# A change to a kernel

A Trainium2 kernel in Tile for eight cores. Each change is traced through the code before it is run; then its result is given, and at the end why.

## The reference

~~~python
import jax, jax.numpy as jnp
from jax import lax
import numpy as np
D_MODEL = 1024
BATCH = 1
SEQ = 1024
DEPTH = 1
MEM_LEN = 256
GLA_HEADS = 4
GLA_DK = 64
GLA_DV = 128
GLA_RANK = 16
GLA_TAU = 16.0
GLA_CHUNK = 64
GLA_QK = GLA_HEADS * GLA_DK
GLA_V = GLA_HEADS * GLA_DV
FOX_HEADS = 4
FOX_HD = 128
FOX_W = FOX_HEADS * FOX_HD
FOX_BLOCK = 128
MEM_HEADS = 4
MEM_HD = 128
MEM_W = MEM_HEADS * MEM_HD
N_BRANCH = 3
BRANCH_W = 512
D_FF = -(-8 * D_MODEL // (3 * 256)) * 256
EPS = 1e-6
IN_SIZES = (GLA_QK, GLA_QK, GLA_V, GLA_V, GLA_RANK,
            FOX_W, FOX_W, FOX_W, FOX_HEADS,
            MEM_W,
            N_BRANCH * D_MODEL)
IN_WIDTH = sum(IN_SIZES)
IN_OFFSETS = tuple(int(o) for o in np.cumsum(IN_SIZES)[:-1])
kernel_name = "hybrid_gla_fox_mem_parallel_trunk"
def _rmsnorm(x, g):
    xf = x.astype(jnp.float32)
    y = xf * lax.rsqrt(jnp.mean(xf * xf, axis=-1, keepdims=True) + EPS)
    return (y * g.astype(jnp.float32)).astype(x.dtype)
def _heads(t, n):
    b, s, w = t.shape
    return t.reshape(b, s, n, w // n).transpose(0, 2, 1, 3)
def _merge(t):
    b, h, s, d = t.shape
    return t.transpose(0, 2, 1, 3).reshape(b, s, h * d)
def _gla(q, k, v, log_a):
    out_dtype = v.dtype
    b, h, s, dk = q.shape
    dv = v.shape[-1]
    c = GLA_CHUNK
    n = s // c
    qc = (q.astype(jnp.float32) * (GLA_DK ** -0.5)).reshape(b, h, n, c, dk)
    kc = k.astype(jnp.float32).reshape(b, h, n, c, dk)
    vc = v.astype(jnp.float32).reshape(b, h, n, c, dv)
    cum = jnp.cumsum(log_a.astype(jnp.float32).reshape(b, h, n, c, dk), axis=-2)
    cum_last = cum[..., -1:, :]
    q_in = qc * jnp.exp(cum)
    k_in = kc * jnp.exp(-cum)
    k_out = kc * jnp.exp(cum_last - cum)
    tril = jnp.tril(jnp.ones((c, c), dtype=bool))
    attn = jnp.where(tril, jnp.einsum('bhncd,bhnsd->bhncs', q_in, k_in), 0.0)
    o_intra = jnp.einsum('bhncs,bhnsv->bhncv', attn, vc)
    chunk_state = jnp.einsum('bhncd,bhncv->bhndv', k_out, vc)
    decay = jnp.exp(cum_last[..., 0, :])
    def step(state, inp):
        d, cs = inp
        return d[..., None] * state + cs, state
    _, s_in = lax.scan(step, jnp.zeros((b, h, dk, dv), jnp.float32),
                       (jnp.moveaxis(decay, 2, 0), jnp.moveaxis(chunk_state, 2, 0)))
    s_in = jnp.moveaxis(s_in, 0, 2)
    o_inter = jnp.einsum('bhncd,bhndv->bhncv', q_in, s_in)
    return (o_intra + o_inter).reshape(b, h, s, dv).astype(out_dtype)
def _fox(q, k, v, log_f):
    b, h, s, hd = q.shape
    nb = s // FOX_BLOCK
    scale = hd ** -0.5
    cum = jnp.cumsum(log_f, axis=-1)
    qb = jnp.moveaxis(q.reshape(b, h, nb, FOX_BLOCK, hd), 2, 0)
    cb = jnp.moveaxis(cum.reshape(b, h, nb, FOX_BLOCK), 2, 0)
    starts = jnp.arange(nb, dtype=jnp.int32) * FOX_BLOCK
    kpos = jnp.arange(s, dtype=jnp.int32)
    def block(args):
        q_i, c_i, i0 = args
        logits = (jnp.einsum('bhqd,bhkd->bhqk', q_i, k).astype(jnp.float32) * scale
                  + c_i[..., None] - cum[:, :, None, :])
        qpos = i0 + jnp.arange(FOX_BLOCK, dtype=jnp.int32)
        mask = kpos[None, :] <= qpos[:, None]
        p = jax.nn.softmax(jnp.where(mask, logits, -jnp.inf), axis=-1)
        return jnp.einsum('bhqk,bhkd->bhqd', p.astype(v.dtype), v)
    out = lax.map(block, (qb, cb, starts))
    return jnp.moveaxis(out, 0, 2).reshape(b, h, s, hd)
def _cross(q, k, v):
    logits = jnp.einsum('bhqd,bhkd->bhqk', q, k).astype(jnp.float32) * (q.shape[-1] ** -0.5)
    p = jax.nn.softmax(logits, axis=-1)
    return jnp.einsum('bhqk,bhkd->bhqd', p.astype(v.dtype), v)
def setup_float32(seed: int = 0) -> dict:
    key = jax.random.key(0)
    ks = jax.random.split(key, 24)
    L, D = DEPTH, D_MODEL
    def nrm(k, shape, scale):
        return jax.random.normal(k, shape, jnp.float32) * scale
    def gain(k, shape):
        return 1.0 + 0.02 * jax.random.normal(k, shape, jnp.float32)
    return {
        "x": nrm(ks[0], (BATCH, SEQ, D), 1.0),
        "mem": nrm(ks[1], (BATCH, MEM_LEN, D), 1.0),
        "g_mix": gain(ks[2], (L, D)),
        "w_in": nrm(ks[3], (L, D, IN_WIDTH), D ** -0.5),
        "w_gla_a2": nrm(ks[4], (L, GLA_RANK, GLA_QK), GLA_RANK ** -0.5),
        "b_gla_a": nrm(ks[5], (L, GLA_QK), 0.1),
        "g_gla_out": gain(ks[6], (L, GLA_V)),
        "b_fox_f": nrm(ks[7], (L, FOX_HEADS), 0.1),
        "g_fox_q": gain(ks[8], (L, FOX_HD)),
        "g_fox_k": gain(ks[9], (L, FOX_HD)),
        "g_mem": gain(ks[10], (L, D)),
        "w_mem_kv": nrm(ks[11], (L, D, 2 * MEM_W), D ** -0.5),
        "g_mem_q": gain(ks[12], (L, MEM_HD)),
        "g_mem_k": gain(ks[13], (L, MEM_HD)),
        "b_gate": nrm(ks[14], (L, N_BRANCH * D), 0.1),
        "w_branch": nrm(ks[15], (L, N_BRANCH, BRANCH_W, D), BRANCH_W ** -0.5),
        "w_out": nrm(ks[16], (L, D, D), D ** -0.5),
        "g_ffn": gain(ks[17], (L, D)),
        "w_ffn_gate": nrm(ks[18], (L, D, D_FF), D ** -0.5),
        "w_ffn_up": nrm(ks[19], (L, D, D_FF), D ** -0.5),
        "w_ffn_down": nrm(ks[20], (L, D_FF, D), D_FF ** -0.5),
    }
def reference_float32(x, mem, g_mix, w_in, w_gla_a2, b_gla_a, g_gla_out, b_fox_f, g_fox_q, g_fox_k,
              g_mem, w_mem_kv, g_mem_q, g_mem_k, b_gate, w_branch, w_out,
              g_ffn, w_ffn_gate, w_ffn_up, w_ffn_down):
    for l in range(DEPTH):
        h = _rmsnorm(x, g_mix[l])
        proj = h @ w_in[l]
        (gq, gk, gv, gg, ga1, fq, fk, fv, ff, mq, bg) = jnp.split(proj, IN_OFFSETS, axis=-1)
        log_a = jax.nn.log_sigmoid((ga1 @ w_gla_a2[l] + b_gla_a[l]).astype(jnp.float32)) / GLA_TAU
        o_gla = _gla(_heads(gq, GLA_HEADS), _heads(gk, GLA_HEADS), _heads(gv, GLA_HEADS),
                     _heads(log_a, GLA_HEADS))
        o_gla = _rmsnorm(o_gla, g_gla_out[l].reshape(GLA_HEADS, 1, GLA_DV))
        y_gla = _merge(o_gla) * jax.nn.silu(gg)
        log_f = jax.nn.log_sigmoid((ff + b_fox_f[l]).astype(jnp.float32)).transpose(0, 2, 1)
        o_fox = _fox(_rmsnorm(_heads(fq, FOX_HEADS), g_fox_q[l]),
                     _rmsnorm(_heads(fk, FOX_HEADS), g_fox_k[l]),
                     _heads(fv, FOX_HEADS), log_f)
        y_fox = _merge(o_fox)
        mkv = _rmsnorm(mem, g_mem[l]) @ w_mem_kv[l]
        mk, mv = jnp.split(mkv, 2, axis=-1)
        o_mem = _cross(_rmsnorm(_heads(mq, MEM_HEADS), g_mem_q[l]),
                       _rmsnorm(_heads(mk, MEM_HEADS), g_mem_k[l]),
                       _heads(mv, MEM_HEADS))
        y_mem = _merge(o_mem)
        gates = jax.nn.sigmoid(bg + b_gate[l])
        merged = None
        for i, y_b in enumerate((y_gla, y_fox, y_mem)):
            term = gates[..., i * D_MODEL:(i + 1) * D_MODEL] * (y_b @ w_branch[l, i])
            merged = term if merged is None else merged + term
        x = x + merged @ w_out[l]
        h2 = _rmsnorm(x, g_ffn[l])
        x = x + (jax.nn.silu(h2 @ w_ffn_gate[l]) * (h2 @ w_ffn_up[l])) @ w_ffn_down[l]
    return x
_drawn_inputs = setup_float32
def setup_float32(seed=0):
    import zlib
    import numpy as np
    out = dict(_drawn_inputs(seed))
    spreads = {}
    factors = {'g_mix': 3.068,
     'b_gla_a': 3.701,
     'g_gla_out': 8.0,
     'b_fox_f': 5.207,
     'g_fox_q': 8.0,
     'g_fox_k': 8.0,
     'g_mem': 8.0,
     'g_mem_q': 8.0,
     'g_mem_k': 8.0,
     'b_gate': 3.035,
     'g_ffn': 11.713}
    for name, (base, spread) in spreads.items():
        noise = np.random.default_rng([zlib.crc32(name.encode()), seed]).standard_normal(out[name].shape)
        drawn = base * np.exp(spread * noise) if base else spread * noise
        out[name] = __import__('jax').numpy.asarray(drawn.astype(out[name].dtype))
    for name, factor in factors.items():
        out[name] = (out[name] * factor).astype(out[name].dtype)
    return out
def setup_inputs():
    return {k: jnp.asarray(v).astype(jnp.bfloat16) for k, v in setup_float32(0).items()}
def reference(**inputs):
    out = reference_float32(**{k: v.astype(jnp.float32) for k, v in inputs.items()})
    return jax.tree.map(lambda v: v.astype(jnp.bfloat16), out)
~~~

## The kernel

This version passes the check below. Parts that the changes do not touch are left out, as marked.

~~~python
from contextlib import ExitStack
import numpy as np
import concourse.bass as bass
from concourse import mybir
from concourse.kernels.custom_comms.operand import get_peer_info
from concourse.libnrt import PhysicalAddress, logical_to_physical_core_id
F32 = mybir.dt.float32
BF = mybir.dt.bfloat16
ACT = mybir.ActivationFunctionType
ALU = mybir.AluOpType
AX = mybir.AxisListType
D = 1024
RG = [list(range(8))]
HD = 128
EPS = 1e-6
NEG = -1.0e30
HEADC = ("core_a", "core_b")
ALLC = ("core_a", "core_b", "hbm")
GQ, GK, GV, GG, GA, FQ, FK, FV, FF_, MQ, BG = 0, 256, 512, 1024, 1536, 1552, 2064, 2576, 3088, 3092, 3604
DFF = 2816
HID = DFF // 8
WPIPE = 3
def input_shard_spec():
    return {
        "w_gla_a2": (None, None, HEADC),
        "b_gla_a": (None, HEADC),
        "g_gla_out": (None, HEADC),
        "b_fox_f": (None, HEADC),
        "w_branch": (None, None, None, ALLC),
        "w_ffn_gate": (None, None, ALLC),
        "w_ffn_up": (None, None, ALLC),
    }
def peer(arm, rank):
    base = arm.logical - arm.logical % 8
    pa = PhysicalAddress.from_phys(logical_to_physical_core_id(base + rank, arm.node_id_4), node_id=arm.node_id_4)
    i = get_peer_info(arm.pa, pa)
    return dict(pid=i.peer_pid, routing_id=i.peer_routing_id, dma_engine_mask=i.peer_dma_mask)
def kernel(tc, ins, outs):
# ... lines 39 to 70 left out
    ):
        def bank(tag, bufs):
            def f(shape=(128, 512)):
                return ps.tile(list(shape), F32, name=tag, tag=tag, bufs=bufs)
            return f
        mm_ps, fx_ps, sm_ps, gp_ps = bank("mm", 2), bank("fx", 2), bank("sm", 1), bank("gp", 1)
        def swap_halves(dst, src, ns):
            with tc.collective(replica_groups=RG, shared_outs=[dst], sems=1, alternate_barrier_sems=True) as cc:
                (recv,) = cc.sems
                for arm in tc.SwitchCoreId([mybir.EngineType.Pool], n=128):
                    cc.remote_dma(dst, src, remote_sem=recv, **peer(arm, arm.logical % 8 ^ 1))
                cc.wait_inc(recv, 16, acquire=[dst], expected_ns=ns)
        def tp_ps(shape=(128, 1024)):
            return ps.tile(list(shape), BF, name="tp", tag="tp", bufs=2)
        def warm(n, after):
            t = gp_ps()
            with tc.issue_after(after.ins):
                for _ in range(n):
                    nc.tensor.matmul(t[:], lhsT=idb, rhs=hT2[:, 0, 0, :], start=True, stop=True)
        k32 = pp.tile([128, 516], F32, name="k32")
        kbf = pp.tile([128, 384], BF, name="kbf")
# ... lines 92 to 94 left out
        idb, mqk, m01 = (kbf[:, n * 128:(n + 1) * 128] for n in range(3))
        ones32 = pp.tile([128, 128], F32, name="ones32")
        nc.gpsimd.memset(ones32[:], 1.0)
        oneb = pp.tile([128, 128], BF, name="oneb")
        nc.gpsimd.memset(oneb[:], 1.0)
        epsb = pp.tile([128, 1], F32, name="epsb")
        nc.gpsimd.memset(epsb[:], EPS)
        def rsqrt_act(dst, src):
            nc.scalar.activation(dst, src, ACT.Ln, bias=epsb[:])
            nc.scalar.activation(dst, dst, ACT.Exp, scale=-0.5)
        def rsqrt_dve(pool, dst, src):
            n = src.shape[1]
            xe = pool.tile([128, n], F32, name="nr_x", tag="nr_x", bufs=2)
            xh = pool.tile([128, n], F32, name="nr_h", tag="nr_h", bufs=2)
            t = pool.tile([128, n], F32, name="nr_t", tag="nr_t", bufs=2)
            I32 = mybir.dt.int32
            nc.vector.tensor_scalar(xe[:], src, EPS, None, ALU.add)
            nc.vector.tensor_scalar(xh[:], src, EPS, -0.5, ALU.add, ALU.mult)
            nc.vector.tensor_scalar(t[:].bitcast(I32), xe[:].bitcast(I32), 1, None, ALU.arith_shift_right)
            nc.vector.tensor_scalar(dst.bitcast(I32), t[:].bitcast(I32), -1.0, float(0x5F3759DF), ALU.mult, ALU.add)
            for _ in range(2):
                nc.vector.tensor_tensor(t[:], dst, dst, ALU.mult)
                nc.vector.tensor_tensor(t[:], t[:], xh[:], ALU.mult)
                nc.vector.scalar_tensor_tensor(dst, t[:], 1.5, dst, ALU.add, ALU.mult)
        wprev = []
        def wload(dst, src):
            d = nc.sync.dma_start(dst, src)
            wprev.append(d)
            if len(wprev) > WPIPE:
                tc.add_manual_dep(
                    d.ins, wprev[-1 - WPIPE].ins.name,
                    mybir.DependencyInfo(mybir.DependencyClass.Sync, mybir.DependencyReason.DATA),
                    reason="bound the loads in flight",
                )
            return d
        hT2 = pp.tile([128, 2, 8, 512], BF, name="hT")
        hT = hT2[:, 0]
        wgu = pp.tile([128, 2, 8, HID], BF, name="wgu")
        wg = pp.tile([128, 8, 384], BF, name="wg")
        wb = pp.tile([128, 12, 128], BF, name="wb")
        vecs = pp.tile([128, 32], F32, name="vecs")
        gqk = pp.tile([128, 2], F32, name="gqk")
        hbg = pp.tile([128, 3], F32, name="hbg")
        ms = pp.tile([128, 10], F32, name="ms")
        rs = pp.tile([128, 10], F32, name="rs")
        rsbc = pp.tile([128, 1024], BF, name="rsbc")
        late = ExitStack()
        with tc.sbuf_pool(name="yp", bufs=1, reuse_waits="tile") as yp, \
             tc.sbuf_pool(name="x2", bufs=1, reuse_waits="tile") as x2:
          with tc.sbuf_pool(name="x1", bufs=1, side="right") as xp:
            def xload(src, eng):
                t = xp.tile([128, D], BF, name="xt", tag="xt", bufs=6)
                eng.dma_start(t[:], src)
                return t
            xt_own = [xload(x[bass.ds(p * 512 + j * 128, 128), :], nc.sync) for j in range(4)]
            vrow = yp.tile([32, 128], BF, name="vrow")
            vmix = yp.tile([8, 128], BF, name="vmix")
            nc.scalar.dma_start(vmix[:], ins["g_mix"][0].rearrange("(k p) -> k p", p=128))
            bff_b = yp.tile([128, 1], BF, name="bff_b")
            nc.scalar.dma_start(bff_b[:], ins["b_fox_f"][:, :].to_broadcast([128, 1]))
            bff = yp.tile([128, 1], F32, name="bff")
# ... lines 156 to 161 left out
            wa2 = yp.tile([17, 64], BF, name="wa2")
            nc.gpsimd.dma_start(wa2[0:16, :], ins["w_gla_a2"][0])
            nc.gpsimd.dma_start(wa2[16:17, :], ins["b_gla_a"][:, :])
            whd = xp.tile([128, 8, 913], BF, name="whd")
            wsrc = w_in.rearrange("(k p) f -> p k f", p=128)
            def load_head(dst, off, n, mul):
                with nc.allow_non_contiguous_dma(reason="one forget-gate column"):
                    wload(whd[:, :, dst:dst + n], wsrc[:, :, bass.ds(h * mul + off, n)])
# ... lines 170 to 184 left out
            mvalid = yp.tile([128, 1], F32, name="mvalid")
            nc.sync.dma_start(mvalid[:], t32[:, bass.ds(p + 514, 1)])
            xt_mem = [xload(mem[j * 128:(j + 1) * 128, :], nc.sync) for j in range(2)]
            wkv = xp.tile([128, 8, 256], BF, name="wkv")
# ... lines 189 to 192 left out
            for b in (1, 2, 0):
                wload(wg4[:, :, b, :], wsrc[:, :, bass.ds(pid * 128 + BG + b * D, 128)])
            wload(wb[:], ins["w_branch"][0].rearrange("i (h p) n -> p (i h) n", p=128))
            gmix_t = pp.tile([128, 8], F32, name="gmix_t")
# ... lines 197 to 199 left out
            gmix, gmem, gffn = gmix_t[:], vecs[:, 8:16], vecs[:, 16:24]
            def gain_T(xt, dst, g):
                tp = tp_ps([128, 8, 128])
                for k in range(8):
                    nc.tensor.transpose(tp[:, k, :], xt[:, k * 128:(k + 1) * 128], idb)
                nc.vector.tensor_tensor(
                    dst[:, 0:5, :], tp[:, 0:5, :],
                    g[:, 0:5].unsqueeze(2).to_broadcast([128, 5, 128]), ALU.mult)
                for k in range(5, 8):
                    nc.scalar.activation(dst[:, k, :], tp[:, k, :], ACT.Copy, scale=g[:, k:k + 1])
            def mean_sq(xt, n):
                junk = xp.tile([128, D], BF, name="junk", tag="junk", bufs=2)
                if n % 2:
                    nc.scalar.activation(junk[:], xt[:], ACT.Square, scale=D ** -0.5, accum_out=ms[:, n:n + 1])
                else:
                    nc.vector.tensor_tensor_reduce(junk[:], xt[:], xt[:], 1.0 / D, 0.0, ALU.mult, ALU.add, ms[:, n:n + 1])
            kvo = yp.tile([128, 1040], BF, name="kvo")
            dge = yp.tile([128, 6, 128], BF, name="dge")
            def eps_diag(a, b, o):
                t = yp.tile([128, 4], F32, name="epc", tag="epc", bufs=2)
                nc.vector.tensor_scalar(t[:, 0:b - a], ms[:, a:b], EPS, EPS, ALU.add, ALU.mult)
                for n in range(b - a):
                    nc.vector.tensor_scalar(dge[:, o + n, :], idb, t[:, n:n + 1], None, ALU.mult)
# ... lines 223 to 228 left out
            pcc = pstack.enter_context(tc.collective(
                replica_groups=RG, shared_outs=[hT2[:, 1], kvo[:]], sems=2, alternate_barrier_sems=True))
            def to_partner(n, dst, src, ns):
                for arm in tc.SwitchCoreId([mybir.EngineType.Pool], n=128):
                    pcc.remote_dma(dst, src, remote_sem=pcc.sems[n], **peer(arm, arm.logical % 8 ^ 1))
                pcc.wait_inc(pcc.sems[n], 16, acquire=[dst], expected_ns=ns)
            to_partner(0, hT2[:, 1], hT2[:, 0], 8000)
            def proj_T(w, src, n, o, gain, hi, lo, sbank=None):
# ... lines 237 to 239 left out
                sq = xp.tile([128, 512], BF, name="sq", tag="sq", bufs=2)
# ... lines 241 to 245 left out
                r = xp.tile([128, 512], F32, name="rq", tag="rq", bufs=2)
# ... lines 247 to 250 left out
                else:
                    f = xp.tile([128, 512], F32, name="qf", tag="qf", bufs=1)
# ... lines 253 to 256 left out
            bun = yp.tile([128, 1040], BF, name="bun")
# ... lines 258 to 262 left out
            zf = yp.tile([128, 4], F32, name="zf")
# ... lines 264 to 276 left out
            zlf = yp.tile([128, 4], F32, name="zlf")
# ... lines 278 to 280 left out
            lf = yp.tile([128, 4], F32, name="lf")
            nc.vector.scalar_tensor_tensor(lf[:], zf[:], 0.0, zlf[:], ALU.min, ALU.subtract)
            lpre = yp.tile([128, 4], F32, name="lpre")
            lsuf = yp.tile([128, 4], F32, name="lsuf")
# ... lines 285 to 294 left out
            ncj = yp.tile([128, 4], F32, name="ncj")
            nc.vector.tensor_scalar(ncj[:], cps[:, 0, :], -1.0, None, ALU.mult)
            cown = yp.tile([128, 4, 3], BF, name="cown")
            def split3(dst, src):
                t = yp.tile([128, 4], F32, name="sp3", tag="sp3", bufs=2)
                s3 = src.unsqueeze(2)
                nc.vector.tensor_copy(dst[:, :, 0:1], s3)
                nc.vector.tensor_tensor(t[:].unsqueeze(2), s3, dst[:, :, 0:1], ALU.subtract)
                nc.vector.tensor_copy(dst[:, :, 1:2], t[:].unsqueeze(2))
                nc.vector.tensor_tensor(dst[:, :, 2:3], t[:].unsqueeze(2), dst[:, :, 1:2], ALU.subtract)
# ... lines 305 to 316 left out
            qT = yp.tile([128, 2, 512], BF, name="qT")
            mqT = yp.tile([128, 2, 512], BF, name="mqT")
            proj_T(whd[:, :, 128:256], hT, 512, 0, gqk[:, 0:1], qT[:, 0, :], qT[:, 1, :])
            memT = xp.tile([128, 8, 256], BF, name="memT")
# ... lines 321 to 325 left out
            dg2 = x2.tile([128, 8, 128], BF, name="dg", tag="dg", bufs=1)
# ... lines 327 to 334 left out
            p2 = yp.tile([128, 4, 400], F32, name="p2")
            gvb = yp.tile([128, 4, 144], BF, name="gvb")
# ... lines 337 to 343 left out
            mkT = yp.tile([128, 256], BF, name="mkT")
            last_ln = proj_T(wkv[:, :, 0:128], memT, 256, 4, None, mkT[:], None)
            mv = yp.tile([128, 2, 128], BF, name="mv")
# ... lines 347 to 354 left out
            coth = yp.tile([128, 4, 3], BF, name="coth")
            nc.vector.tensor_copy(coth[:], kvo[:, 1024:1036].rearrange("p (t c) -> p t c", t=4))
            nc.vector.tensor_scalar(coth[:, :, 0:1], coth[:, :, 0:1], mvalid[:], None, ALU.add)
            crow = yp.tile([3, 8, 128], BF, name="crow")
# ... lines 359 to 363 left out
            z = xp.tile([128, 4, 64], F32, name="z")
            gaT = xp.tile([32, 512], BF, name="gaT")
# ... lines 366 to 375 left out
            zl = xp.tile([128, 4, 64], F32, name="zl")
# ... lines 377 to 379 left out
            la = xp.tile([128, 4, 64], F32, name="la")
# ... lines 381 to 384 left out
            dec = yp.tile([64, 8], F32, name="dec")
# ... lines 386 to 390 left out
            e3 = xp.tile([128, 4, 64], F32, name="e3")
            e1 = xp.tile([128, 4, 64], F32, name="e1")
            e2 = xp.tile([128, 4, 64], F32, name="e2")
# ... lines 394 to 397 left out
            qi = yp.tile([128, 4, 64], BF, name="qi")
            ki = yp.tile([128, 4, 64], BF, name="ki")
            ko = yp.tile([128, 2, 4, 64], BF, name="ko")
# ... lines 401 to 405 left out
            S32 = yp.tile([64, 9, 128], F32, name="S32")
            dc = yp.tile([64, 8], F32, name="dc")
# ... lines 408 to 418 left out
            T_own = yp.tile([64, 128], BF, name="T_own")
            nc.vector.tensor_copy(T_own[:], S32[:, 8, :])
            T_oth = yp.tile([64, 128], BF, name="T_oth")
            swap_halves(T_oth[:], T_own[:], 4000)
# ... lines 423 to 426 left out
            ybuf = [x2.tile([128, 8, 512], BF, name=f"ybuf{b}") for b in range(3)]
            yT = yp.tile([128, 3, 512], BF, name="yT")
            ystack = ExitStack()
            ycc = ystack.enter_context(tc.collective(replica_groups=RG, shared_outs=[t[:] for t in ybuf], sems=3))
            def send_y(b):
                inc = ycc.remote_dma_broadcast_einops(ybuf[b][:], yT[:, b, :], remote_sem=ycc.sems[b],
                                                      repeat="R p f -> S p R f")
                ycc.wait_inc(ycc.sems[b], inc, acquire=[ybuf[b][:]])
            PT = x2.tile([128, 8, 512], BF, name="PT")
            def fox(j):
                w = (j + 1) * 128
                spo, spw = (fx_ps(), fx_ps()) if j % 2 == 0 else (mm_ps(), mm_ps())
                for q in range(2):
                    nc.tensor.matmul(spo[:], lhsT=qT[:, q, j * 128:(j + 1) * 128], rhs=kT_o, start=(q == 0), stop=False)
                nc.tensor.matmul(spo[:], lhsT=oneb[0:3, :], rhs=cr[:, 0:512], start=False, stop=True)
                for q in range(2):
                    nc.tensor.matmul(spw[:, 0:w], lhsT=qT[:, q, j * 128:(j + 1) * 128], rhs=kT_own[:, 0:w],
                                     start=(q == 0), stop=False, skip_group_check=True)
                nc.tensor.matmul(spw[:, 0:w], lhsT=oneb[0:3, :], rhs=cr[:, 512:512 + w], start=False, stop=False,
                                 skip_group_check=True)
                nc.tensor.matmul(spw[:, w - 128:w], lhsT=idb, rhs=mqk, start=False, stop=True, skip_group_check=True)
                st = yp.tile([128, 6], F32, name="st", tag="st", bufs=2)
                nc.vector.tensor_reduce(st[:, 0:1], spo[:], AX.X, ALU.max, negate=True)
                nc.vector.tensor_reduce(st[:, 1:2], spw[:, 0:w], AX.X, ALU.max, negate=True)
                nc.vector.tensor_tensor(st[:, 2:3], st[:, 0:1], st[:, 1:2], ALU.min)
                P = x2.tile([128, 1024], BF, name="P", tag="P", bufs=2)
                nc.scalar.activation(P[:, 0:512], spo[:], ACT.Exp, bias=st[:, 2:3], accum_out=st[:, 3:4])
                nc.scalar.activation(P[:, 512:512 + w], spw[:, 0:w], ACT.Exp, bias=st[:, 2:3], accum_out=st[:, 4:5])
                nc.vector.tensor_tensor(st[:, 5:6], st[:, 3:4], st[:, 4:5], ALU.add)
                nc.vector.reciprocal(st[:, 5:6], st[:, 5:6])
                nc.vector.tensor_scalar(P[:, 0:512 + w], P[:, 0:512 + w], st[:, 5:6], None, ALU.mult)
                tp = tp_ps([128, 8, 128])
                nk = 5 + j
                for t in range(nk):
                    nc.tensor.transpose(tp[:, t, :], P[:, t * 128:(t + 1) * 128], idb)
                nc.vector.tensor_copy(PT[:, 0:4, j * 128:(j + 1) * 128], tp[:, 0:4, :])
                nc.scalar.copy(PT[:, 4:nk, j * 128:(j + 1) * 128], tp[:, 4:nk, :])
# ... lines 464 to 477 left out
            qkT = yp.tile([64, 2, 4, 128], BF, name="qkT")
# ... lines 479 to 482 left out
            aT = yp.tile([128, 4, 128], BF, name="aT")
            nc.vector.tensor_tensor(aT[:], at[:], m01.unsqueeze(1).to_broadcast([128, 4, 128]), ALU.mult)
            S0 = yp.tile([64, 128], F32, name="S0")
            pf = yp.tile([128, 1], F32, name="pf")
            nc.vector.tensor_scalar(pf[:], mvalid[:], NEG / 2, None, ALU.is_gt)
            nc.vector.tensor_scalar(S0[:], T_oth[:], pf[0:64, :], None, ALU.mult)
            Sb = yp.tile([64, 8, 128], BF, name="Sb")
            nc.scalar.copy(Sb[:], S32[:, 0:8, :])
            Sd = x2.tile([64, 8, 128], BF, name="Sd", tag="dg", bufs=1)
            for n in range(8):
                nc.scalar.activation(Sd[:, n, :], S0[:], ACT.Copy, scale=dc[:, n:n + 1])
            gss = yp.tile([128, 4], F32, name="gss")
            po = sm_ps([128, 4, 128])
            for j in range(4):
                nc.tensor.matmul(po[:, j, :], lhsT=aT[:, j, :], rhs=gv[j], start=True, stop=False, skip_group_check=True)
                for b in range(2):
                    nc.tensor.matmul(po[b * 64:(b + 1) * 64, j, :], lhsT=qkT[:, 0, j, b * 64:(b + 1) * 64],
                                     rhs=Sb[:, 2 * j + b, :], start=False, stop=False, skip_group_check=True)
                    nc.tensor.matmul(po[b * 64:(b + 1) * 64, j, :], lhsT=qkT[:, 0, j, b * 64:(b + 1) * 64],
                                     rhs=Sd[:, 2 * j + b, :], start=False, stop=(b == 1), skip_group_check=True)
                junk = yp.tile([128, 128], BF, name="junkq", tag="junkq", bufs=2)
                nc.scalar.activation(junk[:], po[:, j, :], ACT.Square, scale=HD ** -0.5, accum_out=gss[:, j:j + 1])
            grs = yp.tile([128, 4], F32, name="grs")
            rsqrt_dve(yp, grs[:], gss[:])
            th = x2.tile([128, 4, 128], F32, name="th")
# ... lines 508 to 510 left out
            yg = x2.tile([128, 4, 128], BF, name="yg", tag="b1", bufs=1)
# ... lines 512 to 518 left out
            mmx = yp.tile([128, 4], F32, name="mmx")
            ml = yp.tile([128, 4], F32, name="ml")
            mP = yp.tile([128, 4, 256], BF, name="mP")
            for jj in range(2):
                msc = mm_ps([128, 2, 256])
                for j in range(2):
                    for q in range(2):
                        c0 = (2 * jj + j) * 128
                        nc.tensor.matmul(msc[:, j, :], lhsT=mqT[:, q, c0:c0 + 128], rhs=mkT[:], start=(q == 0), stop=(q == 1))
                nc.vector.tensor_reduce(mmx[:, 2 * jj:2 * jj + 2], msc[:], AX.X, ALU.max, negate=True)
                for j in range(2):
                    a = 2 * jj + j
                    nc.scalar.activation(mP[:, a, :], msc[:, j, :], ACT.Exp, bias=mmx[:, a:a + 1], accum_out=ml[:, a:a + 1])
            nc.vector.reciprocal(ml[:], ml[:])
            nc.vector.tensor_tensor(mP[:], mP[:], ml[:].unsqueeze(2).to_broadcast([128, 4, 256]), ALU.mult)
            mPT = yp.tile([128, 2, 4, 128], BF, name="mPT")
            tpp = tp_ps([128, 2, 4, 128])
            for b in range(2):
                for j in range(4):
                    nc.tensor.transpose(tpp[:, b, j, :], mP[:, j, b * 128:(b + 1) * 128], idb)
            nc.vector.tensor_copy(mPT[:], tpp[:])
            po = mm_ps()
            for b in range(2):
                nc.tensor.matmul(po[:], lhsT=mv[:, b, :], rhs=mPT[:, b].rearrange("p j q -> p (j q)"),
                                 start=(b == 0), stop=(b == 1))
            nc.scalar.copy(yT[:, 2, :], po[:])
            send_y(2)
          lp = late.enter_context(tc.sbuf_pool(name="lp", bufs=1, side="right", reuse_waits="tile"))
          if True:
            wout = lp.tile([128, 8, 1024], BF, name="wout")
            wd = [lp.tile([128, 8, 1024], BF, name=f"wd{b}") for b in range(3)]
# ... lines 550 to 562 left out
            gts = x2.tile([128, 3, 1024], BF, name="gts")
            for b in (1, 2, 0):
                for ph in range(2):
# ... lines 566 to 570 left out
                    gs = x2.tile([128, 512], F32, name="gs", tag="f2", bufs=2)
# ... lines 572 to 574 left out
            mT = lp.tile([128, 1024], BF, name="mT")
            acc = [lp.tile([128, 512], F32, name="acc", tag="acc", bufs=2) for _ in range(2)]
            for n_, b in enumerate((1, 2, 0)):
                for a in range(2):
# ... lines 579 to 585 left out
                    else:
                        t = x2.tile([128, 512], F32, name="gt", tag="f2", bufs=2)
# ... lines 588 to 590 left out
            mrec = pp.tile([128, 8, 128], BF, name="mrec")
            warm(8, bmm)
            with tc.collective(replica_groups=RG, shared_outs=[mrec[:]], sems=1) as cc:
                (recv,) = cc.sems
                inc = cc.remote_dma_broadcast_einops(
                    mrec[:], mT[:].rearrange("p (s r) -> p s r", s=8), remote_sem=recv, rearrange="R p S r -> S p R r")
                cc.wait_inc(recv, inc, acquire=[mrec[:]])
        with tc.sbuf_pool(name="zp", bufs=1, reuse_waits="tile") as zp_:
            xo = zp_.tile([128, D], BF, name="xo")
            nc.sync.dma_start(xo[:], x[bass.ds(pid * 128, 128), :])
            x1 = zp_.tile([128, D], F32, name="x1")
            ms3 = zp_.tile([128, 4], F32, name="ms3")
            ha = [zp_.tile([128, 8, 256], BF, name=f"h2a{c}") for c in range(4)]
            rsall = zp_.tile([128, 8, 128], BF, name="rsall")
# ... lines 605 to 608 left out
            for c in range(4):
# ... lines 610 to 613 left out
                x1b = zp_.tile([128, 256], BF, name="x1b", tag="x1b", bufs=2)
# ... lines 615 to 618 left out
                h2T = zp_.tile([128, 2, 128], BF, name="h2T", tag="h2T", bufs=4)
                nc.vector.tensor_tensor(h2T[:], tp[:], gffn[:, 2 * c:2 * c + 2].unsqueeze(2).to_broadcast([128, 2, 128]), ALU.mult)
                inc = hcc.remote_dma_broadcast_einops(ha[c][:], h2T[:].rearrange("p k r -> p (k r)"),
                                                      remote_sem=hcc.sems[c], repeat="R p f -> S p R f")
                hcc.wait_inc(hcc.sems[c], inc, acquire=[ha[c][:]])
                nc.vector.scalar_tensor_tensor(x1[:, cols], op[:], 0.5, xo[:, cols], ALU.mult, ALU.add)
                junk = zp_.tile([128, 256], BF, name="junkx", tag="junkx", bufs=2)
                nc.scalar.activation(junk[:], x1[:, cols], ACT.Square, scale=D ** -0.5, accum_out=ms3[:, c:c + 1])
            warm(12, tmm)
            mst = zp_.tile([128, 1], F32, name="mst")
            nc.vector.tensor_reduce(mst[:], ms3[:], AX.X, ALU.add)
            rs3 = zp_.tile([128, 1], F32, name="rs3")
            rsqrt_dve(zp_, rs3[:], mst[:])
            dg3 = zp_.tile([128, 128], BF, name="dg3")
# ... lines 633 to 635 left out
            rsrow = zp_.tile([128, 128], BF, name="rsrow")
            nc.vector.tensor_copy(rsrow[:], rp[:])
            inc = hcc.remote_dma_broadcast_einops(rsall[:], rsrow[:], remote_sem=hcc.sems[4], repeat="R p f -> S p R f")
            hcc.wait_inc(hcc.sems[4], inc, acquire=[rsall[:]])
            hstack.close()
            actT = [zp_.tile([128, 8, 128], BF, name=f"actT{b}") for b in range(3)]
            nc.gpsimd.memset(actT[2][96:128], 0.0)
            arec = [zp_.tile([128, 8, 128], BF, name=f"arec{b}") for b in range(3)]
            units = [(b, hf) for b in range(3) for hf in range(2)]
            acc_ps = {}
            def ffn_half(u, c):
                b, hf = u
                nq = 128 if b < 2 else HID - 256
                if c == 0:
                    mk = ((mm_ps, mm_ps), (fx_ps, fx_ps), (gp_ps, sm_ps))[units.index(u) % 3]
                    acc_ps[u] = (mk[0](), mk[1]())
                for w_ in range(2):
                    for k in range(2):
                        nc.tensor.matmul(acc_ps[u][w_][0:nq, :].rearrange("p (s r) -> p s r", s=4),
                                         lhsT=wgu[:, w_, 2 * c + k, b * 128:b * 128 + nq],
                                         rhs=h2a[c][:, 4 * hf:4 * hf + 4, k, :],
                                         start=(c == 0 and k == 0), stop=(c == 3 and k == 1))
            def ffn_out(u):
# ... lines 659 to 662 left out
                g1 = zp_.tile([128, 512], F32, name="g1", tag="g1", bufs=2)
                u1 = zp_.tile([128, 512], F32, name="u1", tag="u1", bufs=2)
                sl = zp_.tile([128, 512], F32, name="sl", tag="sl", bufs=2)
# ... lines 666 to 670 left out
                if hf == 1:
                    inc = acc_.remote_dma_broadcast_einops(arec[b][:], actT[b][:], remote_sem=acc_.sems[b],
                                                           rearrange="R p S r -> S p R r")
                    acc_.wait_inc(acc_.sems[b], inc, acquire=[arec[b][:]])
            astack = ExitStack()
            acc_ = astack.enter_context(tc.collective(replica_groups=RG, shared_outs=[t[:] for t in arec], sems=3))
# ... lines 677 to 689 left out
            def down(n, bs):
                c0, w = blocks[n]
                for b in bs:
                    nq = 128 if b < 2 else HID - 256
                    for r in range(8):
                        nc.tensor.matmul(dps_[n][:], lhsT=arec[b][0:nq, r, :], rhs=wd[b][0:nq, r, c0:c0 + w],
                                         start=(b == 0 and r == 0), stop=(b == 2 and r == 7))
            hflat = hT2[:].rearrange("p h k r -> p (h k r)")
            oall = [hflat[:, 7 * c0:7 * (c0 + w)].rearrange("p (r c) -> p r c", r=7) for c0, w in blocks]
            def emit(n):
                c0, w = blocks[n]
                ob = zp_.tile([128, 384], BF, name="ob", tag="ob", bufs=4)
# ... lines 702 to 728 left out
~~~

## The check

Each version is built for the chip and then run in the instruction-level simulator with its race detector on. The run must end, and the outputs must be finite and agree with the reference within bounds. A version can fail by a data race, a semaphore race, a deadlock, NaN or inf, wrong values, a read of memory that it has not written, or a refusal by the build. The simulator fills memory that was never written with NaN and refuses most reads of bytes that still belong to an earlier tile. Tile gives a tile its slot at its first write; tiles of one tag take their slots in the order in which the code first writes them, while other ready work may be reordered; a deadlock over slots is found when the kernel is built.

## Change 1, to the kernel above

~~~diff
--- before.py
+++ after.py
@@ -74,12 +74,6 @@
                 return ps.tile(list(shape), F32, name=tag, tag=tag, bufs=bufs)
             return f
         mm_ps, fx_ps, sm_ps, gp_ps = bank("mm", 2), bank("fx", 2), bank("sm", 1), bank("gp", 1)
-        def swap_halves(dst, src, ns):
-            with tc.collective(replica_groups=RG, shared_outs=[dst], sems=1, alternate_barrier_sems=True) as cc:
-                (recv,) = cc.sems
-                for arm in tc.SwitchCoreId([mybir.EngineType.Pool], n=128):
-                    cc.remote_dma(dst, src, remote_sem=recv, **peer(arm, arm.logical % 8 ^ 1))
-                cc.wait_inc(recv, 16, acquire=[dst], expected_ns=ns)
         def tp_ps(shape=(128, 1024)):
             return ps.tile(list(shape), BF, name="tp", tag="tp", bufs=2)
         def warm(n, after):
@@ -190,7 +184,7 @@
             wload(wkv[:, :, 0:128], msrc[:, :, bass.ds(h * 128, 128)])
             wload(wkv[:, :, 128:256], msrc[:, :, bass.ds(h * 128 + 512, 128)])
             wg4 = wg[:].rearrange("p k (i n) -> p k i n", i=3)
-            for b in (1, 2, 0):
+            for b in (2, 1, 0):
                 wload(wg4[:, :, b, :], wsrc[:, :, bass.ds(pid * 128 + BG + b * D, 128)])
             wload(wb[:], ins["w_branch"][0].rearrange("i (h p) n -> p (i h) n", p=128))
             gmix_t = pp.tile([128, 8], F32, name="gmix_t")
@@ -419,103 +413,21 @@
             T_own = yp.tile([64, 128], BF, name="T_own")
             nc.vector.tensor_copy(T_own[:], S32[:, 8, :])
             T_oth = yp.tile([64, 128], BF, name="T_oth")
-            swap_halves(T_oth[:], T_own[:], 4000)
+            ybuf = [x2.tile([128, 8, 512], BF, name=f"ybuf{b}") for b in range(3)]
+            ystack = ExitStack()
+            ycc = ystack.enter_context(tc.collective(replica_groups=RG, shared_outs=[t[:] for t in ybuf] + [T_oth[:]], sems=4))
+            for arm in tc.SwitchCoreId([mybir.EngineType.Pool], n=128):
+                ycc.remote_dma(T_oth[:], T_own[:], remote_sem=ycc.sems[3], **peer(arm, arm.logical % 8 ^ 1))
+            ycc.wait_inc(ycc.sems[3], 16, acquire=[T_oth[:]], expected_ns=4000)
             for n in range(7):
                 nc.vector.tensor_tensor(dc[:, n + 1:n + 2], dc[:, n:n + 1], dec[:, n:n + 1], ALU.mult)
             nc.vector.scalar_tensor_tensor(qi[:], p2[:, :, 0:64], 0.125, e1[:], ALU.mult, ALU.mult)
             nc.vector.tensor_tensor(ki[:], p2[:, :, 64:128], e2[:], ALU.mult)
-            ybuf = [x2.tile([128, 8, 512], BF, name=f"ybuf{b}") for b in range(3)]
             yT = yp.tile([128, 3, 512], BF, name="yT")
-            ystack = ExitStack()
-            ycc = ystack.enter_context(tc.collective(replica_groups=RG, shared_outs=[t[:] for t in ybuf], sems=3))
             def send_y(b):
                 inc = ycc.remote_dma_broadcast_einops(ybuf[b][:], yT[:, b, :], remote_sem=ycc.sems[b],
                                                       repeat="R p f -> S p R f")
                 ycc.wait_inc(ycc.sems[b], inc, acquire=[ybuf[b][:]])
-            PT = x2.tile([128, 8, 512], BF, name="PT")
-            def fox(j):
-                w = (j + 1) * 128
-                spo, spw = (fx_ps(), fx_ps()) if j % 2 == 0 else (mm_ps(), mm_ps())
-                for q in range(2):
-                    nc.tensor.matmul(spo[:], lhsT=qT[:, q, j * 128:(j + 1) * 128], rhs=kT_o, start=(q == 0), stop=False)
-                nc.tensor.matmul(spo[:], lhsT=oneb[0:3, :], rhs=cr[:, 0:512], start=False, stop=True)
-                for q in range(2):
-                    nc.tensor.matmul(spw[:, 0:w], lhsT=qT[:, q, j * 128:(j + 1) * 128], rhs=kT_own[:, 0:w],
-                                     start=(q == 0), stop=False, skip_group_check=True)
-                nc.tensor.matmul(spw[:, 0:w], lhsT=oneb[0:3, :], rhs=cr[:, 512:512 + w], start=False, stop=False,
-                                 skip_group_check=True)
-                nc.tensor.matmul(spw[:, w - 128:w], lhsT=idb, rhs=mqk, start=False, stop=True, skip_group_check=True)
-                st = yp.tile([128, 6], F32, name="st", tag="st", bufs=2)
-                nc.vector.tensor_reduce(st[:, 0:1], spo[:], AX.X, ALU.max, negate=True)
-                nc.vector.tensor_reduce(st[:, 1:2], spw[:, 0:w], AX.X, ALU.max, negate=True)
-                nc.vector.tensor_tensor(st[:, 2:3], st[:, 0:1], st[:, 1:2], ALU.min)
-                P = x2.tile([128, 1024], BF, name="P", tag="P", bufs=2)
-                nc.scalar.activation(P[:, 0:512], spo[:], ACT.Exp, bias=st[:, 2:3], accum_out=st[:, 3:4])
-                nc.scalar.activation(P[:, 512:512 + w], spw[:, 0:w], ACT.Exp, bias=st[:, 2:3], accum_out=st[:, 4:5])
-                nc.vector.tensor_tensor(st[:, 5:6], st[:, 3:4], st[:, 4:5], ALU.add)
-                nc.vector.reciprocal(st[:, 5:6], st[:, 5:6])
-                nc.vector.tensor_scalar(P[:, 0:512 + w], P[:, 0:512 + w], st[:, 5:6], None, ALU.mult)
-                tp = tp_ps([128, 8, 128])
-                nk = 5 + j
-                for t in range(nk):
-                    nc.tensor.transpose(tp[:, t, :], P[:, t * 128:(t + 1) * 128], idb)
-                nc.vector.tensor_copy(PT[:, 0:4, j * 128:(j + 1) * 128], tp[:, 0:4, :])
-                nc.scalar.copy(PT[:, 4:nk, j * 128:(j + 1) * 128], tp[:, 4:nk, :])
-            for j in range(4):
-                fox(j)
-            po = mm_ps()
-            for t in range(8):
-                q0 = 0 if t < 4 else (t - 4) * 128
-                vv = v_o[:, t, :] if t < 4 else v_own[:, t - 4, :]
-                nc.tensor.matmul(po[:, q0:512], lhsT=vv, rhs=PT[:, t, q0:512], start=(t == 0), stop=(t == 7),
-                                 skip_group_check=True)
-            nc.vector.tensor_copy(yT[:, 1, :], po[:])
-            send_y(1)
-            tpq = tp_ps([64, 2, 4, 128])
-            for j in range(4):
-                nc.tensor.transpose(tpq[:, 0, j, :], qi[:, j, :], idb)
-                nc.tensor.transpose(tpq[:, 1, j, :], ki[:, j, :], idb)
-            qkT = yp.tile([64, 2, 4, 128], BF, name="qkT")
-            nc.vector.tensor_copy(qkT[:], tpq[:])
-            at = sm_ps([128, 4, 128])
-            for j in range(4):
-                nc.tensor.matmul(at[:, j, :], lhsT=qkT[:, 1, j, :], rhs=qkT[:, 0, j, :], start=True, stop=True)
-            aT = yp.tile([128, 4, 128], BF, name="aT")
-            nc.vector.tensor_tensor(aT[:], at[:], m01.unsqueeze(1).to_broadcast([128, 4, 128]), ALU.mult)
-            S0 = yp.tile([64, 128], F32, name="S0")
-            pf = yp.tile([128, 1], F32, name="pf")
-            nc.vector.tensor_scalar(pf[:], mvalid[:], NEG / 2, None, ALU.is_gt)
-            nc.vector.tensor_scalar(S0[:], T_oth[:], pf[0:64, :], None, ALU.mult)
-            Sb = yp.tile([64, 8, 128], BF, name="Sb")
-            nc.scalar.copy(Sb[:], S32[:, 0:8, :])
-            Sd = x2.tile([64, 8, 128], BF, name="Sd", tag="dg", bufs=1)
-            for n in range(8):
-                nc.scalar.activation(Sd[:, n, :], S0[:], ACT.Copy, scale=dc[:, n:n + 1])
-            gss = yp.tile([128, 4], F32, name="gss")
-            po = sm_ps([128, 4, 128])
-            for j in range(4):
-                nc.tensor.matmul(po[:, j, :], lhsT=aT[:, j, :], rhs=gv[j], start=True, stop=False, skip_group_check=True)
-                for b in range(2):
-                    nc.tensor.matmul(po[b * 64:(b + 1) * 64, j, :], lhsT=qkT[:, 0, j, b * 64:(b + 1) * 64],
-                                     rhs=Sb[:, 2 * j + b, :], start=False, stop=False, skip_group_check=True)
-                    nc.tensor.matmul(po[b * 64:(b + 1) * 64, j, :], lhsT=qkT[:, 0, j, b * 64:(b + 1) * 64],
-                                     rhs=Sd[:, 2 * j + b, :], start=False, stop=(b == 1), skip_group_check=True)
-                junk = yp.tile([128, 128], BF, name="junkq", tag="junkq", bufs=2)
-                nc.scalar.activation(junk[:], po[:, j, :], ACT.Square, scale=HD ** -0.5, accum_out=gss[:, j:j + 1])
-            grs = yp.tile([128, 4], F32, name="grs")
-            rsqrt_dve(yp, grs[:], gss[:])
-            th = x2.tile([128, 4, 128], F32, name="th")
-            with tc.issue_after(last_ln.ins), tc.issue_after(last_ln2.ins):
-                nc.scalar.activation(th[:], p2[:, :, 272:400], ACT.Tanh, scale=0.5)
-            nc.vector.scalar_tensor_tensor(th[:], th[:], 1.0, p2[:, :, 272:400], ALU.add, ALU.mult)
-            yg = x2.tile([128, 4, 128], BF, name="yg", tag="b1", bufs=1)
-            for j in range(4):
-                nc.vector.scalar_tensor_tensor(yg[:, j, :], po[:, j, :], grs[:, j:j + 1], th[:, j, :], ALU.mult, ALU.mult)
-            tp = tp_ps([128, 512])
-            for j in range(4):
-                nc.tensor.transpose(tp[:, j * 128:(j + 1) * 128], yg[:, j, :], idb)
-            nc.vector.tensor_scalar(yT[:, 0, :], tp[:], vecs[:, 31:32], 0.5, ALU.mult, ALU.mult)
-            send_y(0)
             mmx = yp.tile([128, 4], F32, name="mmx")
             ml = yp.tile([128, 4], F32, name="ml")
             mP = yp.tile([128, 4, 256], BF, name="mP")
@@ -543,6 +455,93 @@
                                  start=(b == 0), stop=(b == 1))
             nc.scalar.copy(yT[:, 2, :], po[:])
             send_y(2)
+            PT = x2.tile([128, 8, 512], BF, name="PT")
+            def fox(j):
+                w = (j + 1) * 128
+                spo, spw = (mm_ps(), mm_ps()) if j == 2 else (fx_ps(), fx_ps())
+                for q in range(2):
+                    nc.tensor.matmul(spo[:], lhsT=qT[:, q, j * 128:(j + 1) * 128], rhs=kT_o, start=(q == 0), stop=False)
+                nc.tensor.matmul(spo[:], lhsT=oneb[0:3, :], rhs=cr[:, 0:512], start=False, stop=True)
+                for q in range(2):
+                    nc.tensor.matmul(spw[:, 0:w], lhsT=qT[:, q, j * 128:(j + 1) * 128], rhs=kT_own[:, 0:w],
+                                     start=(q == 0), stop=False, skip_group_check=True)
+                nc.tensor.matmul(spw[:, 0:w], lhsT=oneb[0:3, :], rhs=cr[:, 512:512 + w], start=False, stop=False,
+                                 skip_group_check=True)
+                nc.tensor.matmul(spw[:, w - 128:w], lhsT=idb, rhs=mqk, start=False, stop=True, skip_group_check=True)
+                st = yp.tile([128, 6], F32, name="st", tag="st", bufs=2)
+                nc.vector.tensor_reduce(st[:, 0:1], spo[:], AX.X, ALU.max, negate=True)
+                nc.vector.tensor_reduce(st[:, 1:2], spw[:, 0:w], AX.X, ALU.max, negate=True)
+                nc.vector.tensor_tensor(st[:, 2:3], st[:, 0:1], st[:, 1:2], ALU.min)
+                P = x2.tile([128, 1024], BF, name="P", tag="P", bufs=2)
+                nc.scalar.activation(P[:, 0:512], spo[:], ACT.Exp, bias=st[:, 2:3], accum_out=st[:, 3:4])
+                nc.scalar.activation(P[:, 512:512 + w], spw[:, 0:w], ACT.Exp, bias=st[:, 2:3], accum_out=st[:, 4:5])
+                nc.vector.tensor_tensor(st[:, 5:6], st[:, 3:4], st[:, 4:5], ALU.add)
+                nc.vector.reciprocal(st[:, 5:6], st[:, 5:6])
+                nc.vector.tensor_scalar(P[:, 0:512 + w], P[:, 0:512 + w], st[:, 5:6], None, ALU.mult)
+                tp = tp_ps([128, 8, 128])
+                nk = 5 + j
+                for t in range(nk):
+                    nc.tensor.transpose(tp[:, t, :], P[:, t * 128:(t + 1) * 128], idb)
+                nc.vector.tensor_copy(PT[:, 0:4, j * 128:(j + 1) * 128], tp[:, 0:4, :])
+                nc.scalar.copy(PT[:, 4:nk, j * 128:(j + 1) * 128], tp[:, 4:nk, :])
+            for j in range(4):
+                fox(j)
+            po = mm_ps()
+            for t in range(8):
+                q0 = 0 if t < 4 else (t - 4) * 128
+                vv = v_o[:, t, :] if t < 4 else v_own[:, t - 4, :]
+                nc.tensor.matmul(po[:, q0:512], lhsT=vv, rhs=PT[:, t, q0:512], start=(t == 0), stop=(t == 7),
+                                 skip_group_check=True)
+            nc.vector.tensor_copy(yT[:, 1, :], po[:])
+            send_y(1)
+            tpq = tp_ps([64, 2, 4, 128])
+            for j in range(4):
+                nc.tensor.transpose(tpq[:, 0, j, :], qi[:, j, :], idb)
+                nc.tensor.transpose(tpq[:, 1, j, :], ki[:, j, :], idb)
+            qkT = yp.tile([64, 2, 4, 128], BF, name="qkT")
+            nc.vector.tensor_copy(qkT[:], tpq[:])
+            at = sm_ps([128, 4, 128])
+            for j in range(4):
+                nc.tensor.matmul(at[:, j, :], lhsT=qkT[:, 1, j, :], rhs=qkT[:, 0, j, :], start=True, stop=True)
+            aT = yp.tile([128, 4, 128], BF, name="aT")
+            nc.vector.tensor_tensor(aT[:], at[:], m01.unsqueeze(1).to_broadcast([128, 4, 128]), ALU.mult)
+            qd = yp.tile([64, 4, 128], BF, name="qd")
+            nc.vector.tensor_tensor(qd[:].rearrange("p j (b r) -> p (j b) r", b=2),
+                                    qkT[:, 0].rearrange("p j (b r) -> p (j b) r", b=2),
+                                    dc[:].unsqueeze(2).to_broadcast([64, 8, 64]), ALU.mult)
+            Sb = yp.tile([64, 8, 128], BF, name="Sb")
+            nc.scalar.copy(Sb[:], S32[:, 0:8, :])
+            gss = yp.tile([128, 4], F32, name="gss")
+            po = sm_ps([128, 4, 128])
+            nc.tensor.matmul(po[:].rearrange("p j c -> p (j c)"), lhsT=vrow[0:1, :], rhs=hT[0:1, 0, :], start=True, stop=False,
+                             skip_group_check=True)
+            for j in range(4):
+                nc.tensor.matmul(po[:, j, :], lhsT=aT[:, j, :], rhs=gv[j], start=False, stop=False, skip_group_check=True)
+                for b in range(2):
+                    nc.tensor.matmul(po[b * 64:(b + 1) * 64, j, :], lhsT=qkT[:, 0, j, b * 64:(b + 1) * 64],
+                                     rhs=Sb[:, 2 * j + b, :], start=False, stop=False, skip_group_check=True)
+            S0 = yp.tile([64, 128], BF, name="S0")
+            pf = yp.tile([128, 1], F32, name="pf")
+            nc.vector.tensor_scalar(pf[:], mvalid[:], NEG / 2, None, ALU.is_gt)
+            nc.vector.tensor_scalar(S0[:], T_oth[:], pf[0:64, :], None, ALU.mult)
+            for j in range(4):
+                nc.tensor.matmul(po[:, j, :], lhsT=qd[:, j, :], rhs=S0[:], start=False, stop=True, skip_group_check=True)
+                junk = yp.tile([128, 128], BF, name="junkq", tag="junkq", bufs=2)
+                nc.scalar.activation(junk[:], po[:, j, :], ACT.Square, scale=HD ** -0.5, accum_out=gss[:, j:j + 1])
+            grs = yp.tile([128, 4], F32, name="grs")
+            rsqrt_dve(yp, grs[:], gss[:])
+            th = x2.tile([128, 4, 128], F32, name="th")
+            with tc.issue_after(last_ln.ins), tc.issue_after(last_ln2.ins):
+                nc.scalar.activation(th[:], p2[:, :, 272:400], ACT.Tanh, scale=0.5)
+            nc.vector.scalar_tensor_tensor(th[:], th[:], 1.0, p2[:, :, 272:400], ALU.add, ALU.mult)
+            yg = x2.tile([128, 4, 128], BF, name="yg", tag="b1", bufs=1)
+            for j in range(4):
+                nc.vector.scalar_tensor_tensor(yg[:, j, :], po[:, j, :], grs[:, j:j + 1], th[:, j, :], ALU.mult, ALU.mult)
+            tp = tp_ps([128, 512])
+            for j in range(4):
+                nc.tensor.transpose(tp[:, j * 128:(j + 1) * 128], yg[:, j, :], idb)
+            nc.vector.tensor_scalar(yT[:, 0, :], tp[:], vecs[:, 31:32], 0.5, ALU.mult, ALU.mult)
+            send_y(0)
           lp = late.enter_context(tc.sbuf_pool(name="lp", bufs=1, side="right", reuse_waits="tile"))
           if True:
             wout = lp.tile([128, 8, 1024], BF, name="wout")
@@ -561,7 +560,7 @@
             ystack.close()
             gate_banks = iter((gp_ps, gp_ps, gp_ps, fx_ps, gp_ps, fx_ps))
             gts = x2.tile([128, 3, 1024], BF, name="gts")
-            for b in (1, 2, 0):
+            for b in (2, 1, 0):
                 for ph in range(2):
                     half = p_s if ph == 0 else 1 - p_s
                     gp = next(gate_banks)()
@@ -574,7 +573,7 @@
                         nc.scalar.activation(gts[:, b, bass.ds(half * 512, 512)], gs[:], ACT.Tanh, bias=hbg[:, b:b + 1], scale=0.5)
             mT = lp.tile([128, 1024], BF, name="mT")
             acc = [lp.tile([128, 512], F32, name="acc", tag="acc", bufs=2) for _ in range(2)]
-            for n_, b in enumerate((1, 2, 0)):
+            for n_, b in enumerate((2, 1, 0)):
                 for a in range(2):
                     bp = mm_ps()
                     for hh in range(4):
~~~

### Trace

1. Hunks in order.
 - `swap_halves` is deleted, with its own collective (`sems=1`, alternate barrier semaphores).
 - The `wg4` loads run in order (2, 1, 0).
 - `ybuf` and `ycc` move up; `ycc` gains `T_oth` in `shared_outs` and a fourth semaphore, and the half swap uses `ycc.sems[3]`.
 - The memory branch (tags `mm`, `tp`) moves ahead of `fox`.
 - `fox` takes `mm` only at j == 2 and `fx` otherwise.
 - `Sd` (x2, tag `dg`) goes; `qd` [64,4,128] BF comes in; `S0` becomes BF.
 - `po` (tag `sm`) gets one seed matmul from `vrow[0:1, :]` and `hT[0:1, 0, :]`.
 - The gate loop and the branch sum run in order (2, 1, 0).

2. Swap on `ycc.sems[3]`. Does any increment meet the wrong wait? `send_y(b)` uses `sems[0..2]`, and the swap alone uses index 3. With `sems=4` the index exists. One partner sends one `remote_dma`, and `wait_inc(..., 16)` expects 16, as in `to_partner`. Both rank r and rank r^1 execute the same arm shape, so each receives exactly one write. Pool runs the swap, then sends for 2, 1, 0 on every core, so no core waits for a send that a peer has placed behind an opposite wait.

3. Does the collective hold `T_oth` unsafely? `acquire=[T_oth[:]]` hands the bytes to the later reader `tensor_scalar(S0[:], T_oth[:], ...)`. `T_own` is written once, from `S32[:, 8, :]`, before the send and never again. `T_oth` is a single yp tile.

4. Does the earlier entry need a slot that is freed only later? `ybuf0..2` have distinct default tags in x2. The tiles `dg`, `b1`, `f2`, `P`, `PT` have their own tags. No printed line makes a `ybuf` slot wait on work placed after the swap. `Sd` was a second tenant of `dg`; its removal leaves `dg2` alone there, so no wait is lost for a remaining tile. The close of `pcc` lies in left-out lines, as does the meaning of the barrier alternation; neither is guessed at. `ycc` and the later `mrec` collective both already use the default barrier form in succession.

5. PSUM `mm`, two slots. First writes in code order: `msc` jj=0, `msc` jj=1, the memory `po`, fox j=2 `spo`, fox j=2 `spw`, the fox `po`. `msc` jj=0 is read by a reduce and two Exps, then freed for the memory `po`; `msc` jj=1 is freed likewise. `scalar.copy(yT[:, 2, :], po[:])` frees the next. None of these releases depends on a later `mm` tile.

6. PSUM `fx`, two slots. j=0 takes both. j=1 takes both after j=0's two reduces and two Exps. j=2 uses `mm`. j=3 takes `fx` after j=1's readers. The bank waits point backwards, so there is no cycle. `tp` order is `tpp`, four fox tiles, `tpq`, the final `tp`; every earlier one is copied out before the third next needs it.

7. Operands of the moved memory branch: `mqT`, `mkT`, `mv` are all declared before the swap. `yT` is declared before `send_y`. `send_y` is defined before `send_y(2)`. The name `po` is rebound three times, but each reader follows its own binding: `yT[:, 2]`, then `yT[:, 1]`, then the GLA reads.

8. `qd`. `qkT[:, 0]` is [64, 4, 128]; the view `p j (b r) -> p (j b) r` gives [64, 8, 64], with strides 128 and 64 merging. Column n = 2j + b is multiplied by `dc[:, n]`. Trip j=0: rows 0-63 by `dc[:,0]`, rows 64-127 by `dc[:,1]`. Trip j=3: `dc[:,6]`, `dc[:,7]`. Before: q^T (dc_n * S0); now (q * dc_n)^T S0. The partition is dk in both, so the product is the same up to a bf16 rounding that has moved. `for n in range(7)` writes `dc[:, 1..7]` earlier. All operands start at partition 0 in SBUF, so VectorE's start quadrants agree.

9. `S0` in BF: `T_oth` is BF and `pf` is 0 or 1, so the product is exact. `lhsT=qd[:, j, :]` is [64,128] and `rhs=S0[:]` is [64,128], both BF, output [128,128]: legal.

10. Accumulation in `po`, one bank of 512 fp32. The old code had `start=True` per j with each j finished before the next. Now all j intra terms are written first and the S0 term of each j later. Per-j starts would have cleared earlier bits: the Trainium skill's PSUM page says that a first matmul clears the whole bank over the quadrants it writes. The new code has one start: the seed, K=1, M=128, N=512, over all four quadrants and all columns. It sets every bit, so the 128-row and 64-row `start=False` matmuls all add. The running order is right provided that the seed is zero.

11. Is the seed zero? It is the outer product of `vrow` row 0 and `hT` row 0. `hT[:, 0, :]` is finite data, still live, since `hT2` is reused only by `oall` at the end. `vrow` is [32,128]; its writers are in left-out lines. The printed uses of `vecs` are columns 8:16 (`gmem`), 16:24 (`gffn`) and 31. `gmix` comes from `gmix_t` instead, so columns 0:8 have no printed reader and rows 0:8 look like filler for a 32-row transpose. A zeroed filler gives a seed of exactly 0; a leftover gain there would give wrong values and unwritten bytes would give an unwritten read. The printed lines do not decide this; they do not show a nonzero row.

12. Between S0 trips, ScalarE's Square reads `po[:, j, :]` while TensorE would write j+1 into the same bank. The bank-level dependency tracking orders the pair. `stop=True` at j does not alter bits, per the same PSUM page, so j=1 still adds.

13. Gate and branch order. `gate_banks` gives gp, gp, gp, fx, gp, fx by position, not by b, so six draws remain. `gts[:, b, ...]`, `hbg[:, b:b + 1]` and `wg4[:, :, b, :]` all index by b. The sum uses `enumerate`, with the position in `n_`; its first-term test is left out. `wb` is one load, so its order does not matter. `ybuf` arrives as 2, 1, 0, matching the sum.

14. Space: x2 loses `Sd` only if it was the largest in `dg`, and `dg2` [128,8,128] BF has the same 2 KiB. In yp, `qd` adds 1 KiB and `S0` drops 256 bytes: small.

15. Weighing: the semaphores, slots, shapes and algebra all close. The riskiest new access is the read of `vrow[0:1, :]` as a zero row; the seed with `start=True` over the whole bank closes the accumulation, while its value rests on unseen lines. Should it fail, wrong values or an unwritten read would come first; a barrier-semaphore effect of dropping the alternating swap is the next, weaker risk. The forecast is a pass.

Verdict before the run: it passes the check (chance of passing: 77 in 100).

### Result

The version passed the check.

## Why change 1 passed

A near version gave wrong values:

~~~text
AssertionError: relative error 1.069108e+00 > 2e-2
assert 1.069107566083209 < 0.02
~~~

From that version to this one:

~~~diff
--- before.py
+++ after.py
@@ -514,6 +514,8 @@
             gss = yp.tile([128, 4], F32, name="gss")
             po = sm_ps([128, 4, 128])
-            for j in range(4):
-                nc.tensor.matmul(po[:, j, :], lhsT=aT[:, j, :], rhs=gv[j], start=True, stop=False, skip_group_check=True)
+            nc.tensor.matmul(po[:].rearrange("p j c -> p (j c)"), lhsT=vrow[0:1, :], rhs=hT[0:1, 0, :], start=True, stop=False,
+                             skip_group_check=True)
+            for j in range(4):
+                nc.tensor.matmul(po[:, j, :], lhsT=aT[:, j, :], rhs=gv[j], start=False, stop=False, skip_group_check=True)
                 for b in range(2):
                     nc.tensor.matmul(po[b * 64:(b + 1) * 64, j, :], lhsT=qkT[:, 0, j, b * 64:(b + 1) * 64],
~~~

The place most likely to break is the accumulation in `po`, one PSUM bank for all four j. The change moves the `S0` matmuls into a later loop, so four groups stay open in the same bank at once. The PSUM page says that a `first_mm` matmul clears the written-bits of the whole 2 KiB bank on the quadrants it writes, and that a later matmul without it overwrites where the bit is clear.

In the near version each `matmul(po[:, j, :], lhsT=aT[:, j, :], ..., start=True` cleared the bits of the columns of the earlier j. When the later loop added `qd` times `S0`, the columns of j = 0 to 2 had clear bits, so that product replaced their partial sums; only j = 3 still added. That fits the finite error, 1.069 against 0.02.

The passing version has one `start=True`, on the seed over all 512 columns and 128 rows. It sets every bit, and each later matmul has `start=False` and adds. The seed's value must vanish or be negligible for that; `vrow`'s writers are left out, so the pass supports this without showing the row. The kernel before the change was safe because each j finished its sums before the next j's start.

On a chip. No chip run of this version is shown, and a pass in the simulator leaves that open.

The trace in hindsight. The forecast was right. Step 10 decided it: it names the bank-wide clear and the single start that avoids it. Step 11 rested on left-out lines and guessed that row 0 of `vrow` is filler; the pass settles that doubt for the check's inputs. Step 2 concludes rightly that no core waits behind an opposite wait, but the order of Pool's sends is not the reason: `wait_inc` by default executes nothing and holds no engine; later accesses of the `acquire` buffers wait for the count. Its count of 16 on `sems[3]` stands. Step 6 misplaces a reuse in "before the third next needs it": tag `tp` has `bufs=2`, so the second next tile already needs one of the two slots freed; its conclusion holds, since the copies that free a slot depend on no later `tp` tile. Step 14's figures recount: `qd` is 1024 bytes per partition, `S0` shrinks from 512 to 256, and `dg2` is 2048. Step 4's doubt about the barriers is settled by the run, in the simulator only.

To carry over. When a change splits accumulation groups in one PSUM bank so that they are open together, check that in each quadrant added to later only the first matmul issued there has `start=True` (its clear reaches all columns of the bank on the quadrants it writes, and a column it does not write is overwritten by the next matmul there) and that what it writes leaves the sum unharmed, or, on trn2, that the region is memset to 0 first and no matmul there has `start=True`.
